# A change to a kernel

A Trainium2 kernel in raw Bass. Each change is traced through the code before it is run; then its result is given, and at the end why.

## The inputs

From the reference program:

~~~python
D_MODEL = 1024
BATCH = 1
SEQ = 512
DEPTH = 2
GRID_W = 64
CTX_LEN = 256
N_Q_HEADS = 8
N_KV_HEADS = 2
GQA_GROUP = N_Q_HEADS // N_KV_HEADS
HEAD_DIM = 128
ATTN_WIDTH = N_Q_HEADS * HEAD_DIM
KV_WIDTH = N_KV_HEADS * HEAD_DIM
ROPE_THETA = 10000.0
ROPE_FREQS = HEAD_DIM // 4
Q_BLOCK = 128
ATTN_SCALE = 1.0 / math.sqrt(HEAD_DIM)
GMLP_WIDTH = D_MODEL
GMLP_GROUPS = 4
GMLP_GROUP_DIM = GMLP_WIDTH // GMLP_GROUPS
CHUNK = 128
CONV_WIDTH = D_MODEL
CONV_KERNEL = 31
CONV_PAD = CONV_KERNEL // 2
N_BRANCHES = 3
D_FF = 4 * D_MODEL
EPS = 1e-6
Q_OFF = 0
K_OFF = Q_OFF + ATTN_WIDTH
V_OFF = K_OFF + KV_WIDTH
GU_OFF = V_OFF + KV_WIDTH
GV_OFF = GU_OFF + GMLP_WIDTH
CG_OFF = GV_OFF + GMLP_WIDTH
GATE_OFF = CG_OFF + 2 * CONV_WIDTH
IN_COLS = GATE_OFF + N_BRANCHES * D_MODEL
DEPTH_2 = 1
HEAD_DIM_2 = 64
GDN_HEADS = 6
GDN_CONV = 4
GDN_CHUNK = 64
GDN_WIDTH = GDN_HEADS * HEAD_DIM_2
NSA_HEADS = 6
NSA_KV_HEADS = 2
NSA_GROUP = NSA_HEADS // NSA_KV_HEADS
CMP_LEN = 32
WINDOW = 512
def setup_inputs(seed=0):
    out = dict(first_inputs(seed))
    for name, value in second_inputs(seed + 1).items():
        if name != "x":
            out[name + "_2"] = value
    return out
def setup_inputs(seed=0):
    import zlib
    import numpy as np
    out = dict(_drawn_inputs(seed))
    spreads = {}
    factors = {'ctx': 4.208,
     'q_norm_g': 8.0,
     'k_norm_g': 8.0,
     'conv_b': 7.147,
     'conv_norm_b': 8.0,
     'norm_mix_2': 5.479,
     'gdn_norm_2': 8.0,
     'nsa_q_norm_2': 8.0,
     'nsa_k_norm_2': 8.0,
     'cmp_pos_2': 6.276,
     'norm_ffn_2': 4.411}
    for name, (base, spread) in spreads.items():
        noise = np.random.default_rng([zlib.crc32(name.encode()), seed]).standard_normal(out[name].shape)
        drawn = base * np.exp(spread * noise) if base else spread * noise
        out[name] = __import__('jax').numpy.asarray(drawn.astype(out[name].dtype))
    for name, factor in factors.items():
        out[name] = (out[name] * factor).astype(out[name].dtype)
    return out
~~~

## The kernel

This version passes the check below. Parts that the changes do not touch are left out, as marked.

~~~python
from contextlib import ExitStack
import numpy as np
import concourse.bass as bass
from concourse import mybir
F32 = mybir.dt.float32
ALU = mybir.AluOpType
ACT = mybir.ActivationFunctionType
AX = mybir.AxisListType
P = 128
DM = 1024
KT = DM // P
TOK, CTX = 512, 256
NALL = TOK + CTX
MT, CT = TOK // P, CTX // P
AT = MT + CT
DEPTH = 2
HEADS, KVH, HD = 8, 2, 128
CONVK = 31
# ... lines 19 to 25 left out
    def __init__(self, sem, per_run, base=0):
        self.sem, self.per_run, self.base = sem, per_run, base
    def at(self, run, n):
        return self.sem, self.base + sum(self.per_run[:run]) + n
class Chain:
    def __init__(self, engine, sem):
        self.engine, self.sem, self.n, self.turn, self.per_turn = engine, sem, 0, 0, 0
    def link(self, instruction):
        instruction.then_inc(self.sem, 1)
        self.n += 1
        self.engine.wait_ge(self.sem, self.n + self.turn)
    def note(self, instruction):
        instruction.then_inc(self.sem, 1)
        self.n += 1
    def meet(self, back=0):
        self.engine.wait_ge(self.sem, self.n - back + self.turn)
    def enter(self, i, steps):
        self.turn, self.entry, self.steps = i * steps, self.n, steps
    def leave(self, turns):
        assert self.n - self.entry == self.steps, (self.n - self.entry, self.steps)
        self.turn, self.n = 0, self.entry + turns * self.steps
def build_program(nc, t, out):
    ctx = ExitStack()
    with ctx:
        def sbuf(name, shape, dt=F32):
            return ctx.enter_context(nc.sbuf_tensor("sb_" + name, shape, dt))
        def semaphore(name):
            return ctx.enter_context(nc.semaphore(name))
        def signal(name, *per_run, after=None):
            if after is not None:
                return Signal(after.sem, per_run, after.base + sum(after.per_run))
            return Signal(semaphore(name), per_run)
# ... lines 58 to 67 left out
        ident = sbuf("ident", [P, P])
# ... lines 69 to 74 left out
        cstate = sbuf("cstate", [P, 384])
# ... lines 76 to 82 left out
        psum = ctx.enter_context(nc.psum_tensor("psum", [P, 8 * 512], F32))
        mods = nc.dram_tensor("mods", (DEPTH, 2, 6 * DM), F32, kind="Internal").ap()
        def bank(b, n=512, at=0):
            return psum[:, b * 512 + at:b * 512 + at + n]
# ... lines 87 to 104 left out
        SN, SG, SY, SQ = 0, 6, 12, 24
# ... lines 106 to 176 left out
        BR = [KT] * (3 * DEPTH)
        s_bg_ps = signal("bg_ps", *BR)
        s_bg_sb = signal("bg_sb", *BR)
        s_bo_ps = signal("bo_ps", *BR)
        s_bo_sb = signal("bo_sb", *BR)
# ... lines 182 to 307 left out
        def mlp_act(fn, act, ch, run, add_pair=None, norm_pair=None):
# ... lines 309 to 338 left out
        def mlp_dve(dve, ch, run, into, early=None, before_last=None, add_pair=None, norm_pair=None):
# ... lines 340 to 343 left out
            def up_sums(e):
# ... lines 345 to 351 left out
                tt(s_[:, 2, :, :], a12, s_[:, 1, :, :], ALU.subtract).then_inc(s_w1_s.sem, 1)
            def token_sums():
# ... lines 354 to 356 left out
                tt(t_[:, 0, :, :], b12, b11, ALU.subtract).then_inc(s_ht_t.sem, 1)
                dve.wait_ge(*s_norm_hi.at(2 * run + 1, n))
                dve.wait_ge(*s_ht_t.at(run, 1))
                tt(t_[:, 1, :, :], b22, t_[:, 0, :, :], ALU.subtract).then_inc(s_ht_t.sem, 1)
                dve.wait_ge(*s_ht_t.at(run, 2))
                tt(t_[:, 2, :, :], t_[:, 1, :, :], b21, ALU.subtract).then_inc(s_ht_t.sem, 1)
                tt(b12, b22, b12, ALU.subtract).then_inc(s_ht_t.sem, 1)
            def down_sums(e):
# ... lines 365 to 371 left out
                tt(t_[:, 2, :, :], t_[:, 1, :, :], b21, ALU.subtract).then_inc(s_w2_t.sem, 1)
            def group_sums(e):
# ... lines 374 to 381 left out
                tt(s_[:, 2, :, :], a12, s_[:, 1, :, :], ALU.subtract).then_inc(s_hid_s.sem, 1)
# ... lines 383 to 461 left out
        def cols(w, c0, r0=0):
            v = w[r0:r0 + DM, :].rearrange("(t p) n -> p t n", p=P)
            return lambda i: v[:, :, bass.ds(c0 + i * COLS, COLS)]
        CH2 = 64
        NCH = TOK // CH2
        H2, D2, KV2 = 6, 64, 2
# ... lines 468 to 471 left out
        PJ_END = MT * PJW
# ... lines 473 to 477 left out
        hflat = ht[:, :, :].rearrange("p a b -> p (a b)")
# ... lines 479 to 484 left out
        conv_in = rc[:, PJ_END:PJ_END + 9 * XW].rearrange("p (c n) -> p c n", c=9)
        conv_out = ra[:, 0:9 * TOK].rearrange("p (c n) -> p c n", c=9)
        pj = rc[:, 0:PJ_END].rearrange("p (t n) -> p t n", t=MT)
# ... lines 488 to 495 stand in the diff
        lt, qkt = by_unit(rc[:, PJ_END:PJ_END + 3072]), by_unit(rc[:, PJ_END + 3072:PJ_END + 6144])
        lm = by_unit(kvflat)
        bt = by_unit(ktflat, 4)
        MASKS = ("prefix", "far", "near", "pair", "pair_t", "l2", "l4", "l8", "l16", "l32", "same", "first", "last")
        mask = {m: xtail[:, i * P:(i + 1) * P] for i, m in enumerate(MASKS)}
        levels = xtail[:, 5 * P:10 * P].rearrange("p (m n) -> p m n", m=5)
# ... lines 502 to 508 stand in the diff
        cmask = gflat[:, 128:256].rearrange("p (t n) -> p t n", t=MT)
        PAIRS = NSAH // 2
        hT = hflat[:, 0:9 * TOK].rearrange("p (g n) -> p g n", g=9)
        kcd = kvflat[:, 0:4 * TOK].rearrange("p (g n) -> p g n", g=4)
# ... lines 513 to 529 left out
        nsq = ring[:, 0, :, :].rearrange("p a b -> p (a b)")[:, 0:MT * 640].rearrange("p (t n) -> p t n", t=MT)
        nprobs = [rb[:, 1024 * i:1024 * (i + 1)].rearrange("p (e n) -> p e n", e=2) for i in range(3)]
        npt = [rb[:, 3072 + 1024 * i:4096 + 1024 * i].rearrange("p (e n) -> p e n", e=2) for i in range(2)]
        bands = rc[:, PJ_END:PJ_END + 1536].rearrange("p (m n) -> p m n", m=12)
        mT = ra[0:D2, 0:2048].rearrange("p (g n) -> p g n", g=4)
        NUNITS = 24
        s_par2 = signal("par2", 16 * 13)
        s_col2_ps = signal("col2_ps", 1)
        s_col2_sb = signal("col2_sb", 1)
        s_cv_ps = signal("cv_ps", 9, after=s_att_s)
        s_cv_sb = signal("cv_sb", 9, after=s_att_e)
        s_pj_ps = signal("pj_ps", 16, after=s_att_t)
        s_pj_sb = signal("pj_sb", 16, after=s_att_pt)
        s_cv_done = signal("cv_done", 9, after=s_att_p)
        s_cv_act = signal("cv_act", 9, after=s_att_sb)
        s_tm_ps = signal("tm_ps", 9, after=s_att_o)
        s_tm_sb = signal("tm_sb", 9, after=s_bg_sb)
# ... lines 547 to 556 stand in the diff
        s_x_cm = signal("x_cm", 40)
        s_bt = signal("bt", 40)
        s_p1_ps = signal("p1_ps", 40)
        s_p1_sb = signal("p1_sb", 40)
# ... lines 561 to 571 stand in the diff
        s_s_up = signal("s_up", 9)
        s_par3 = signal("par3", 16 * 3)
        s_nt_ps = signal("nt_ps", 13)
# ... lines 575 to 609 left out
        def bc(ap, n):
            return ap.unsqueeze(2).to_broadcast([ap.shape[0], ap.shape[1], n])
        def rep(ap, r):
            return ap.unsqueeze(1).to_broadcast([ap.shape[0], r, ap.shape[1]])
        def by_head(ap):
            return ap.rearrange("p (h d) -> p h d", d=D2)
# ... lines 616 to 629 left out
        def second_pool(pool, ch, load):
# ... lines 631 to 652 left out
            pool.wait_ge(*s_nsa_rs.at(0, 1))
            for off, h, gain, at in NORMED:
                for i in range(MT):
# ... lines 656 to 662 stand in the diff
                for br, (off, h, gain, at) in enumerate(NORMED[1:]):
                    k_ = twice(by_head(pj[:, i, off:off + 2 * D2]))
                    g_ = rows2[:, gain:gain + D2].unsqueeze(1).unsqueeze(1).to_broadcast([P, 2, 2, D2])
                    last = pool.tensor_tensor(kdup[:, i, br, :].rearrange("p (h e d) -> p h e d", h=2, e=2), k_, g_,
# ... lines 667 to 669 left out
            pool.wait_ge(*s_s_up.at(0, NCH + 1))
# ... lines 671 to 674 left out
        def second_act(act, ch, fn, root, norm_root, norm_out):
# ... lines 676 to 689 left out
            for c in range(9):
                act.wait_ge(*s_tm_ps.at(0, c + 1))
                fn(qkv2[:, :, c * P:(c + 1) * P], bank(4 + c % 4).rearrange("p (t n) -> p t n", t=MT)).then_inc(s_tm_sb.sem, 1)
            act.wait_ge(*s_sm_dve.at(0, 1))
            fn(small[:, EY, :], small[:, AB, :], ACT.Exp, scale=-1.0).then_inc(s_sm_act.sem, 1)
            fn(rows2[:, R_AL:R_AL + 6], rows2[:, R_AL:R_AL + 6], ACT.Exp).then_inc(s_sm_act.sem, 1)
            fn(small[:, BETA, :].rearrange("p (t h) -> p t h", t=MT), pj[:, :, O_B:O_B + 6], ACT.Sigmoid).then_inc(s_sm_act.sem, 1)
            act.wait_ge(*s_sm_dve.at(0, 2))
            fn(small[:, LN_, :], small[:, UU, :], ACT.Ln).then_inc(s_sm_act.sem, 1)
            act.wait_ge(*s_sm_dve.at(0, 4))
            fn(small[:, EGC, :], small[:, GC, :], ACT.Exp)
            fn(small[:, EKD, :], small[:, KD, :], ACT.Exp)
            fn(glast[:, :, :], glast[:, :, :], ACT.Exp).then_inc(s_sm_act.sem, 1)
            act.wait_ge(*s_sm_dve.at(0, 5))
# ... lines 704 to 729 stand in the diff
                    act.wait_ge(*s_p1_ps.at(0, 8 * level + u + 1))
                    fn(lm[:, u, :, :], bank(u % 2, 384).rearrange("p (h n) -> p h n", h=3)).then_inc(s_p1_sb.sem, 1)
                def turned(u):
# ... lines 733 to 740 left out
                        turned(u - 1)
                if not last_level:
                    turned(7)
# ... lines 744 to 761 stand in the diff
                dst = kcd[:, g, :] if g < 4 else hT[:, g - 4, :]
                fn(dst, bank(g % 4), ACT.Copy, scale=D2 ** -0.5 if 4 <= g < 7 else 1.0).then_inc(s_nt_sb.sem, 1)
            fn(pj[:, :, O_GATE:O_GATE + 18], pj[:, :, O_GATE:O_GATE + 18], ACT.Sigmoid).then_inc(s_sm_act.sem, 1)
# ... lines 765 to 770 left out
            fn(ss[:, SQ:SQ + 24], ss[:, SQ:SQ + 24], ACT.Sqrt, scale=1.0 / D2, bias=eps[:, 0:1]).then_inc(s_sm_act.sem, 1)
            act.wait_ge(*s_sm_dve.at(0, 8))
            fn(ss[0:32, SY:SY + 2], ss[0:32, SY:SY + 2], ACT.Sqrt, scale=1.0 / D2, bias=eps[0:32, 0:1]).then_inc(s_sm_act.sem, 1)
            act.wait_ge(*s_cs_mx.at(0, 1))
            fn(csc, csc, ACT.Exp).then_inc(s_cs_e.sem, 1)
            act.wait_ge(*s_ct_ps.at(0, 1))
            fn(pcT[:, :, :], psum[0:32, 0:3072].rearrange("p (m n) -> p m n", m=24)).then_inc(s_ct_sb.sem, 1)
            def exps(u):
# ... lines 779 to 783 left out
                for e in range(2):
                    at = 2 * (u % 4) + e
                    last = fn(nprobs[u % 3][:, e, 0:n], bank(2 * (u % 2) + e, n), ACT.Exp,
                              bias=red[:, 2 * (u % 2) + e:2 * (u % 2) + e + 1], accum_out=ss[:, SQ + at:SQ + at + 1])
# ... lines 788 to 793 left out
            for u in range(NUNITS):
# ... lines 795 to 799 left out
                fn(npt[u % 2][:, :, 0:n], psum[:, 2048:3072].rearrange("p (e n) -> p e n", e=2)[:, :, 0:n]).then_inc(s_nt2_sb.sem, 1)
# ... lines 801 to 806 left out
            for k in range(2):
                act.wait_ge(*s_yc_ps.at(0, k + 1))
                fn(ycm[:, 6 + k, :], bank(4 + k), ACT.Copy, scale=vflat[:, 36 + k:37 + k]).then_inc(s_y_cm.sem, 1)
# ... lines 810 to 820 left out
        def second_pe(pe, take, turn, norm_turn, product, token_major):
# ... lines 822 to 828 left out
            for c in range(9):
# ... lines 830 to 834 left out
                if c == 1:
# ... lines 836 to 840 left out
                    turn(bank(6, 64), rb[0:64, 2432:2560]).then_inc(s_col2_ps.sem, 1)
# ... lines 842 to 844 left out
            for c in range(9):
# ... lines 846 to 850 left out
                for i in range(MT):
                    last = turn(bank(4 + c % 4, P, i * P), conv_out[:, c, i * P:(i + 1) * P])
# ... lines 853 to 855 left out
            for k, m in enumerate(("prefix", "same", "first", "last")):
                last = pe.matmul(bank(0, 24, 24 * k), mask[m], small[:, G, :], start=True, stop=True)
            last.then_inc(s_gs_ps.sem, 1)
# ... lines 859 to 887 stand in the diff
                for h in range(3):
                    last = turn(bank(u, P, h * P), lm[:, u, h, :])
                last.then_inc(s_lt_ps.sem, 1)
# ... lines 891 to 899 stand in the diff
                    pe.wait_ge(*s_x_cm.at(0, 8 * level + u + 1))
                    if u >= 2:
                        pe.wait_ge(*s_p1_sb.at(0, 8 * level + u - 1))
# ... lines 903 to 914 left out
                for u in range(8):
# ... lines 916 to 920 left out
                    for h in range(3):
                        last = pe.matmul(bank(2 + u % 3, P, h * P), lm[:, u, h, :], xit[:, u, h, :],
# ... lines 923 to 927 left out
                    turn_back(7)
            with pe.Fori(0, 4) as level:
                level_products(level, False)
# ... lines 931 to 969 stand in the diff
            pe.wait_ge(*s_cdup.at(0, 1))
            for g in range(13):
                if g == 4:
# ... lines 973 to 975 left out
                for i in range(MT):
                    last = turn(bank(g % 4, P, i * P), heads_slab(g, i))
# ... lines 978 to 1084 left out
            token_major(s_xw_ps, 0, s_x_mid_part, 4, MT, ycm, (),
                        after=lambda g: norm_turn(5, g - 6, xn_b) if g >= 6 else None)
# ... lines 1087 to 1089 left out
        def second_dve(dve, ch, norm_row, norm_out):
            tt, ts, stt = dve.tensor_tensor, dve.tensor_scalar, dve.scalar_tensor_tensor
            def sm(r):
                return small[:, r, :]
            def th(ap):
                return ap.rearrange("p (t h) -> p t h", t=MT)
            def copy(dst, src_):
                return dve.tensor_copy(dst, src_)
# ... lines 1098 to 1102 left out
            copy(vflat[:, 64:128], bank(6, 64)).then_inc(s_col2_sb.sem, 1)
# ... lines 1104 to 1116 left out
            stt(sm(AB), sm(XA), -1.0, sm(XA), op0=ALU.mult, op1=ALU.max).then_inc(s_sm_dve.sem, 1)
            dve.wait_ge(*s_sm_act.at(0, 1))
            ts(sm(UU), sm(EY), 1.0, None, ALU.add).then_inc(s_sm_dve.sem, 1)
            dve.wait_ge(*s_sm_act.at(0, 4))
            dve.wait_ge(*s_sm_dve.at(0, 2))
            ch.note(stt(sm(EY), sm(UU), 1.0, sm(EY), op0=ALU.subtract, op1=ALU.subtract))
            ch.link(dve.reciprocal(sm(KD), sm(UU)))
            ch.link(tt(sm(EY), sm(EY), sm(KD), ALU.mult))
            ch.link(tt(sm(LN_), sm(LN_), sm(EY), ALU.subtract))
            ch.link(stt(sm(LN_), sm(XA), 0.0, sm(LN_), op0=ALU.max, op1=ALU.add))
            ch.link(tt(th(sm(G)), th(sm(LN_)), rep(rows2[:, R_AL:R_AL + 6], MT), ALU.mult))
# ... lines 1128 to 1134 stand in the diff
            for i in range(MT):
                sq = ra[:, 768 * i:768 * (i + 1)]
                ch.link(tt(sq, qkv2[:, i, 0:768], qkv2[:, i, 0:768], ALU.mult))
                last = dve.tensor_reduce(ss[:, SQ + 12 * i:SQ + 12 * i + 12], by_head(sq), AX.X, ALU.add)
                ch.note(last) if i < MT - 1 else last.then_inc(s_sm_dve.sem, 1)
            dve.wait_ge(*s_sm_act.at(0, 6))
            ch.link(dve.reciprocal(rstd[:, SQ:SQ + 48], ss[:, SQ:SQ + 48]))
            for i in range(MT):
                q_ = rstd[:, SQ + 12 * i:SQ + 12 * i + 6]
                ch.link(ts(q_, q_, D2 ** -0.5, None, ALU.mult))
                last = tt(by_head(qkv2[:, i, 0:768]), by_head(qkv2[:, i, 0:768]),
                          bc(rstd[:, SQ + 12 * i:SQ + 12 * i + 12], D2), ALU.mult)
                ch.link(last) if i < MT - 1 else last.then_inc(s_qk2.sem, 1)
            dve.wait_ge(*s_qk2.at(0, 1))
            for i in range(MT):
                a = slice(6 * i, 6 * i + 6)
                ch.link(tt(by_head(kbe[:, i, :]), by_head(qkv2[:, i, 384:768]), bc(small[:, BETA, a], D2), ALU.mult))
                ch.link(tt(by_head(kbe[:, i, :]), by_head(kbe[:, i, :]), bc(small[:, EGC, a], D2), ALU.mult))
# ... lines 1153 to 1168 stand in the diff
            last.then_inc(s_qd2.sem, 1)
            dve.wait_ge(*s_nsa_sq.at(0, 1))
            dve.tensor_reduce(nss.rearrange("p (t h) -> p t h", t=MT), nsq.rearrange("p t (h d) -> p t h d", d=D2),
                              AX.X, ALU.add).then_inc(s_nsa_ss.sem, 1)
            dve.wait_ge(*s_lq.at(0, 8))
            for u in range(8):
                dve.wait_ge(*s_lt_sb.at(0, u + 1))
                ch.note(tt(xit[:, u, :, :], lt[:, u, :, :], rep(mask["pair_t"], 3), ALU.mult))
                ch.link(tt(xi[:, u, :, :], lm[:, u, :, :], rep(mask["pair"], 3), ALU.mult))
                ch.note(tt(xit[:, u, :, :], rep(ident[:, :], 3), xit[:, u, :, :], ALU.subtract))
                tt(xi[:, u, :, :], rep(ident[:, :], 3), xi[:, u, :, :], ALU.subtract).then_inc(s_x_cm.sem, 1)
            dve.wait_ge(*s_x_cm.at(0, 8))
            dve.wait_ge(*s_lt_sb.at(0, 8))
            with dve.Fori(0, 5) as level:
                def part(u):
                    if u >= 4:
                        dve.wait_ge(*s_p1_ps.at(0, 8 * level + u - 3))
                    tt(bt[:, u % 4, :, :], lt[:, u, :, :],
                           levels[:, level, :].unsqueeze(1).to_broadcast([P, 3, P]), ALU.mult).then_inc(s_bt.sem, 1)
                for u in range(4):
                    part(u)
                for u in range(8):
# ... lines 1191 to 1193 left out
                    tt(xit[:, u, :, :], xit[:, u, :, :], bank(2 + u % 3, 384).rearrange("p (h n) -> p h n", h=3),
                           ALU.subtract).then_inc(s_xx_sb.sem, 1)
            dve.wait_ge(*s_xx_sb.at(0, 40))
            dve.wait_ge(*s_p1_ps.at(0, 40))
            for i in range(MT):
                last = tt(by_head(kdec[:, i, :]), by_head(qkv2[:, i, 384:768]), bc(small[:, EKD, 6 * i:6 * i + 6], D2),
                          ALU.mult)
# ... lines 1201 to 1224 stand in the diff
                dve.wait_ge(*s_nt_sb.at(0, 2 + 2 * s))
                for par in range(2):
                    r = slice(D2 * par, D2 * par + D2)
# ... lines 1228 to 1235 left out
            for i in range(MT):
# ... lines 1237 to 1239 left out
                ch.note(last) if i < MT - 1 else last.then_inc(s_sm_dve.sem, 1)
            dve.wait_ge(*s_sm_act.at(0, 9))
            ch.link(dve.reciprocal(rstd[:, SQ:SQ + 24], ss[:, SQ:SQ + 24]))
            for i in range(MT):
# ... lines 1244 to 1247 left out
                ch.note(last) if i < MT - 1 else last.then_inc(s_sm_dve.sem, 1)
            dve.wait_ge(*s_hct_ps.at(0, 1))
            copy(hidT[:, :, :], bank(5, 256).rearrange("p (k n) -> p k n", k=2)).then_inc(s_hct_sb.sem, 1)
# ... lines 1251 to 1253 left out
            dve.tensor_reduce(ss[0:32, SY:SY + 2], by_head(ctmp), AX.X, ALU.add).then_inc(s_sm_dve.sem, 1)
# ... lines 1255 to 1262 left out
            copy(ckT[:, :, :], bank(7, 96).rearrange("p (g n) -> p g n", g=3)).then_inc(s_ckt_sb.sem, 1)
# ... lines 1264 to 1271 left out
            tt(sc, sc, bc(rstd[:, SQ + 24:SQ + 48], KEYS), ALU.subtract).then_inc(s_cs_mx.sem, 1)
# ... lines 1273 to 1282 left out
            tt(sc, sc, bc(rstd[:, SQ:SQ + 24], KEYS), ALU.mult).then_inc(s_cs_p.sem, 1)
            def peak(u):
                i, g, br = nsa[u]
                two = pair_banks(u)
# ... lines 1287 to 1291 left out
                ts(red[:, 2 * (u % 2):2 * (u % 2) + 2], r_, -1.0, None, ALU.mult).then_inc(s_ns_mx.sem, 1)
# ... lines 1293 to 1331 left out
        def _(sp):
            loaded = [0]
            def fetch(src, freed, width=COLS, sixteen=False, four=False):
# ... lines 1335 to 1338 left out
                dst = ring[:, slot, :, 0:width]
                if sixteen:
                    dst = ring[:, slot, :, :].rearrange("p a b -> p (a b)").rearrange("p (t n) -> p t n", t=16)
                if four:
                    dst = down_block(slot)
                sp.dma_start(dst, src).then_inc(wl[slot], 16)
# ... lines 1345 to 1406 left out
        def _(pool):
            ch = Chain(pool, chain_sem["pool"])
            def load(dst, src, name):
                pool.dma_start(dst, src).then_inc(name.sem, 16)
# ... lines 1411 to 1416 left out
            def late_load(k):
                l, block = late_source(k)
                w, _, _, bias = late_at(k)
# ... lines 1420 to 1436 left out
            for l in range(DEPTH):
# ... lines 1438 to 1463 left out
                for b in range(3):
                    run = 3 * l + b
                    for j in range(KT):
                        pool.wait_ge(*s_bo_sb.at(run, j + 1))
# ... lines 1468 to 1500 left out
        def _(act):
            ch = Chain(act, chain_sem["act"])
            def fn(out_, in_, f=ACT.Copy, **kw):
                return act.activation(out_, in_, f, **kw)
            def root(at, n, width, name):
                fn(ss[:, at:at + n], ss[:, at:at + n], ACT.Sqrt, scale=1.0 / width, bias=eps[:, 0:1]).then_inc(name.sem, 1)
# ... lines 1507 to 1509 left out
            def norm_out(run, part, k):
# ... lines 1511 to 1513 left out
                for j in range(4):
                    last = fn(ht[:, j, i * P:(i + 1) * P], bank(2 * (k % 2), P, j * P), ACT.Identity,
                              scale=fused[:, part, j, v:v + 1], bias=modc[:, 2 * part, j, v:v + 1])
# ... lines 1517 to 1521 left out
            def drain(name, l, out_name, out_of, base, f, after=None):
# ... lines 1523 to 1529 left out
            def attention(l):
                us = units(l)
                def exps(u):
# ... lines 1533 to 1536 left out
                    fn(probs[u % 3][:, 0:nk * P], bank(2 * (u % 2), nk * P), ACT.Exp,
                           scale=HD ** -0.5, bias=red[:, u % 2:u % 2 + 1],
                           accum_out=red[:, 2 + u % 2:3 + u % 2]).then_inc(s_att_e.sem, 1)
                heads = [u for u in range(len(us)) if us[u][4]]
                def head(o):
                    h, col = us[heads[o]][0:2]
# ... lines 1543 to 1567 left out
            def conv_silu(l):
                for j in range(KT):
                    act.wait_ge(*s_normed.at(l, j + 1))
                    for v, (a, m) in enumerate(streams(l)):
                        last = fn(u_cm[:, j, a:a + m], conv_slot(j, v * (TOK + 2 * PAD), m), ACT.Silu,
                                  scale=vec[:, j, CONVK + 3:CONVK + 4], bias=vec[:, j, CONVK + 4:CONVK + 5])
                    last.then_inc(s_conv_cm.sem, 1)
            def gates_out(l, b, j):
                run = 3 * l + b
                act.wait_ge(*s_bg_ps.at(run, j + 1))
# ... lines 1578 to 1591 left out
            for l in range(DEPTH):
# ... lines 1593 to 1627 left out
                for h in range(HEADS + KVH):
                    act.wait_ge(*s_qk_ps.at(l, h + 1))
                    dst = q_cm[:, h, :] if h < HEADS else kt[:, h - HEADS, :]
# ... lines 1631 to 1637 left out
                drain(s_cgb_ps, l, s_cgb_sb, lambda j, v, a, m: conv_slot(j + 1, PAD + v * (TOK + 2 * PAD), m),
                      4, ACT.Sigmoid)
                for b in range(3):
                    run = 3 * l + b
                    for c in range(2):
# ... lines 1643 to 1655 left out
                        for j in range(4 * c, 4 * c + 4):
# ... lines 1657 to 1663 left out
                            last.then_inc(s_bo_sb.sem, 1)
# ... lines 1665 to 1690 left out
        def _(pe):
# ... lines 1692 to 1697 left out
            def turn(out_, in_):
                k = in_.shape[0]
                return pe.transpose(out_, in_, ident[0:k, 0:k])
# ... lines 1701 to 1766 left out
            def attention(l):
                us = units(l)
                heads = [u for u in range(len(us)) if us[u][4]]
                def scores(u):
                    h, col, _, tiles, _ = us[u]
# ... lines 1772 to 1783 left out
                def head(u):
                    h, col, _, tiles, _ = us[u]
# ... lines 1786 to 1814 left out
            for l in range(DEPTH):
# ... lines 1816 to 1845 left out
                for b in range(2):
                    token_major(s_qkv_ps, l, s_qkv_sb, b * n, n, ht, [s_cols_ready.at(l, 1)] if b == 0 else (),
                                after=qkv_late)
# ... lines 1849 to 1852 left out
                channel_major(s_gu_ps, l, s_gu_sb, 2, 0, ht, l, [s_vec_sb.at(0, 1)] if l else (),
                              after=(lambda j: late(LATE0 + j)) if l == 0 else None)
# ... lines 1855 to 1886 left out
                for b, rhs in enumerate((u_cm, q_cm, u_cm)):
# ... lines 1888 to 1896 left out
                    for c in range(2):
                        if b == 2 and c:
                            pass
                        elif b == 2:
                            channel_major(s_bg_ps, run, s_bg_sb, 1, 4, ht, l, [s_bg_sb.at(run - 1, KT), s_mean_sb.at(l, 1)])
                            slot = take()
                            for j in range(4, KT):
# ... lines 1904 to 1906 left out
                                product(4 + 2 * (j % 2), slot, j % 4, ht, streams(l)).then_inc(s_bg_ps.sem, 1)
# ... lines 1908 to 1932 left out
                pe.wait_ge(*s_bo_sb.at(3 * l + 2, KT))
                token_major(s_y_ps, l, s_y_sb, n, n, acc, (),
                            after=lambda g: norm_turn(2 * l + 1, g - n - 2, y_tm) if g >= n + 2 else None)
# ... lines 1936 to 1940 left out
        def _(dve):
            ch = Chain(dve, chain_sem["dve"])
            tt, ts, stt = dve.tensor_tensor, dve.tensor_scalar, dve.scalar_tensor_tensor
            def reciprocal(at, n):
                ch.link(dve.reciprocal(rstd[:, at:at + n], ss[:, at:at + n]))
            def norm_row(run, i, k, rows):
                dve.wait_ge(*s_norm_rms.at(run, k + 1))
                reciprocal(SN + i, 1)
                ts(rows[:, i, :], x[:, i, :], rstd[:, SN + i:SN + i + 1], None, ALU.mult).then_inc(s_norm_xn.sem, 1)
# ... lines 1950 to 1970 left out
            def softmax(l):
                us = units(l)
                def peak(u):
# ... lines 1974 to 1976 left out
                    ts(red[:, u % 2:u % 2 + 1], red[:, 6 + u % 2:7 + u % 2], -(HD ** -0.5), None, ALU.mult).then_inc(s_att_mx.sem, 1)
                peak(0)
                peak(1)
                for u in range(len(us)):
# ... lines 1981 to 1984 left out
                    ts(pr, pr, red[:, 4 + u % 2:5 + u % 2], None, ALU.mult).then_inc(s_att_p.sem, 1)
                    if u + 2 < len(us):
                        peak(u + 2)
            def normalise_heads(l):
# ... lines 1989 to 1993 left out
                for u, (b, i) in enumerate(tiles):
                    heads = 4 if b < 2 else KVH
# ... lines 1996 to 2008 left out
                    def halves(ap):
# ... lines 2010 to 2019 left out
            def convolve(l):
                n = TOK if NT[l] == MT else GW - 2 * PAD
                halves = ((0, n // 2), (n // 2, n - n // 2))
# ... lines 2023 to 2066 left out
            def late_row(k):
                _, _, row, bias = late_at(k)
# ... lines 2069 to 2075 left out
            for l in range(DEPTH):
# ... lines 2077 to 2098 left out
                for b in range(3):
                    for i in range(n if b < 2 else AT):
                        dve.wait_ge(*s_qkv_sb.at(l, g + 1))
                        heads = 4 if b < 2 else KVH
# ... lines 2103 to 2151 left out
                def add_pair(q):
                    two = [rc[:, (1 + k) * DM:(2 + k) * DM] for k in range(2)]
# ... lines 2154 to 2188 left out
    same = i // 64 == j // 64
# ... lines 2190 to 2225 left out
~~~

## The check

Each version is built for the chip and then run in the instruction-level simulator with its race detector on. The run must end, and the outputs must be finite and agree with the reference within bounds. A version can fail by a data race, a semaphore race, a deadlock, NaN or inf, wrong values, a read of memory that it has not written, or a refusal by the build. The simulator fills memory that was never written with NaN and refuses most reads of bytes that still belong to an earlier tile.

## Change 1, to the kernel above

~~~diff
--- before.py
+++ after.py
@@ -488,8 +488,11 @@
         qkv2 = rb[:, 0:MT * QKV].rearrange("p (t n) -> p t n", t=MT)
         kbe = rb[:, MT * QKV:MT * QKV + 1536].rearrange("p (t n) -> p t n", t=MT)
         kdec = ktflat.rearrange("p (t n) -> p t n", t=MT)
-        qT = hflat[0:D2, 0:3072].rearrange("p (h n) -> p h n", h=H2)
-        kT = hflat[0:D2, 3072:6144].rearrange("p (h n) -> p h n", h=H2)
+        HP = H2 // 2
+        qT = hflat[:, 0:HP * TOK].rearrange("p (g n) -> p g n", g=HP)
+        kT = hflat[:, HP * TOK:2 * HP * TOK].rearrange("p (g n) -> p g n", g=HP)
+        def one_head(ap, h, i):
+            return ap[D2 * (h % 2):D2 * (h % 2) + D2, h // 2, i * P:(i + 1) * P]
         def by_unit(ap, n=8):
             return ap.rearrange("p (u h n) -> p u h n", u=n, h=3)
         xi, xit = by_unit(ra[:, 0:3072]), by_unit(ra[:, 3072:6144])
@@ -502,7 +505,7 @@
         NSM = 12
         small = xtail[:, 13 * P:13 * P + NSM * 24].rearrange("p (r n) -> p r n", r=NSM)
         XA, AB, EY, UU, G, GC, NGC, KD, EGC, EKD, LN_, BETA = range(NSM)
-        state = cstate[0:D2, :]
+        state = cstate[:, :].rearrange("p (g d) -> p g d", g=HP)
         glast = sbuf("glast", [P, 2, 24])
         R_AL, R_DT, R_GN, R_QN, R_KN, R_CM = 0, 6, 16, 80, 144, 336
         cneg = gflat[:, 0:128].rearrange("p (t n) -> p t n", t=MT)
@@ -547,10 +550,11 @@
         s_sm_dve = signal("sm_dve", 16)
         s_sm_act = signal("sm_act", 16)
         s_gs_ps = signal("gs_ps", 1)
-        s_h2_ps = signal("h2_ps", 18, after=s_bg_ps)
-        s_h2_sb = signal("h2_sb", 18, after=s_bo_sb)
+        s_h2_ps = signal("h2_ps", 9, after=s_bg_ps)
+        s_h2_sb = signal("h2_sb", 9, after=s_bo_sb)
         s_dec_ps = signal("dec_ps", 8, after=s_bo_ps)
         s_dec_sb = signal("dec_sb", 8)
+        s_dec_m = signal("dec_m", 8)
         s_lq = signal("lq", 8, after=s_att_mx)
         s_lt_ps = signal("lt_ps", 8, after=s_sv_ps)
         s_lt_sb = signal("lt_sb", 8)
@@ -561,11 +565,13 @@
         s_xx_ps = signal("xx_ps", 40)
         s_xx_sb = signal("xx_sb", 40)
         s_xt_ps = signal("xt_ps", 32)
-        s_wu_ps = signal("wu_ps", 8)
-        s_w_sb = signal("w_sb", 8)
-        s_u_sb = signal("u_sb", 8)
+        s_wu_ps = signal("wu_ps", MT)
+        s_w_sb = signal("w_sb", MT)
+        s_u_sb = signal("u_sb", MT)
         s_vs_ps = signal("vs_ps", 8)
         s_vn = signal("vn", 8)
+        s_qs_ps = signal("qs_ps", 8)
+        s_kv_ps = signal("kv_ps", 8)
         s_o2_ps = signal("o2_ps", 8)
         s_o2_sb = signal("o2_sb", 8)
         s_oi_sb = signal("oi_sb", 8)
@@ -656,7 +662,7 @@
                     p_ = by_head(pj[:, i, off:off + h * D2])
                     last = pool.tensor_tensor(p_, p_, bc(nrs[:, 10 * i + at:10 * i + at + h], D2), ALU.mult)
             ch.link(last)
-            pool.wait_ge(*s_wu_ps.at(0, 8))
+            pool.wait_ge(*s_wu_ps.at(0, MT))
             for i in range(MT):
                 q_ = by_head(pj[:, i, O_Q:O_Q + 384])
                 pool.tensor_tensor(q_, q_, rep(rows2[:, R_QN:R_QN + D2], 6), ALU.mult)
@@ -704,26 +710,19 @@
             fn(ss[:, SQ:SQ + 48], ss[:, SQ:SQ + 48], ACT.Sqrt, bias=eps[:, 0:1]).then_inc(s_sm_act.sem, 1)
             def heads_out(g):
                 act.wait_ge(*s_h2_ps.at(0, g + 1))
-                dst = (qT, kT, qT)[g // 6][:, g % 6, :]
-                fn(dst, bank(g % 4)[0:D2, :]).then_inc(s_h2_sb.sem, 1)
-            for g in range(12):
+                fn((qT, kT, qT)[g // HP][:, g % HP, :], bank(g % 4)).then_inc(s_h2_sb.sem, 1)
+            for g in range(2 * HP):
                 heads_out(g)
             for u in range(8):
-                i, h0 = u // 2, 3 * (u % 2)
-                act.wait_ge(*s_dec_ps.at(0, u + 1))
-                for h in range(3):
-                    at = 6 * i + h0 + h
-                    fn(lm[:, u, h, :], bank(4 * (u % 2), P, h * P), ACT.Exp, scale=-1.0,
-                       bias=small[:, GC, at:at + 1])
-                    last = fn(qkt[:, u, h, :], bank(4 * (u % 2) + 1, P, h * P), ACT.Exp,
-                              bias=small[:, NGC, at:at + 1])
-                last.then_inc(s_dec_sb.sem, 1)
+                act.wait_ge(*s_dec_m.at(0, u + 1))
+                fn(lm[:, u, :, :], lm[:, u, :, :], ACT.Exp, scale=-1.0)
+                fn(qkt[:, u, :, :], qkt[:, u, :, :], ACT.Exp).then_inc(s_dec_sb.sem, 1)
             for u in range(8):
                 act.wait_ge(*s_lt_ps.at(0, u + 1))
                 fn(lt[:, u, :, :], bank(u, 384).rearrange("p (h n) -> p h n", h=3)).then_inc(s_lt_sb.sem, 1)
             act.wait_ge(*s_nsa_ss.at(0, 1))
             fn(nss, nss, ACT.Sqrt, scale=1.0 / D2, bias=eps[:, 0:1]).then_inc(s_nsa_rt.sem, 1)
-            for g in range(12, 18):
+            for g in range(2 * HP, 3 * HP):
                 heads_out(g)
             def level_evictions(level, last_level):
                 def first(u):
@@ -744,18 +743,17 @@
             with act.Fori(0, 4) as level:
                 level_evictions(level, False)
             level_evictions(4, True)
-            for u in range(8):
-                i, h0 = u // 2, 3 * (u % 2)
-                act.wait_ge(*s_wu_ps.at(0, u + 1))
-                fn(kT[:, h0:h0 + 3, i * P:(i + 1) * P],
-                       bank(2 * (u % 2), 384)[0:D2, :].rearrange("p (h n) -> p h n", h=3)).then_inc(s_w_sb.sem, 1)
+            for i in range(MT):
+                act.wait_ge(*s_wu_ps.at(0, i + 1))
+                fn(kT[:, :, i * P:(i + 1) * P],
+                   bank(2 * (i % 2), 384).rearrange("p (g n) -> p g n", g=HP)).then_inc(s_w_sb.sem, 1)
             for i in range(MT):
                 last = fn(cdup[:, i, :].rearrange("p (h e d) -> p h e d", h=4, e=2),
                           twice(by_head(pj[:, i, O_KV:O_KV + 4 * D2])))
             last.then_inc(s_cdup.sem, 1)
             for c in range(NCH):
                 i, r = c // 2, slice(CH2 * (c % 2), CH2 * (c % 2) + CH2)
-                act.wait_ge(*s_o2_ps.at(0, c + 1))
+                act.wait_ge(*s_qs_ps.at(0, c + 1))
                 fn(qkv2[r, i, 0:384], bank(1 + c % 2, 384)[r, :]).then_inc(s_o2_sb.sem, 1)
             for g in range(13):
                 act.wait_ge(*s_nt_ps.at(0, g + 1))
@@ -859,29 +857,28 @@
             def heads_cm(g):
                 if g >= 4:
                     pe.wait_ge(*s_h2_sb.at(0, g - 3))
-                at = (0, 384, 0)[g // 6] + (g % 6) * D2
+                at = (0, 384, 0)[g // HP] + (g % HP) * P
                 for i in range(MT):
-                    last = turn(bank(g % 4, P, i * P)[0:D2, :], qkv2[:, i, at:at + D2])
+                    last = turn(bank(g % 4, P, i * P), qkv2[:, i, at:at + P])
                 last.then_inc(s_h2_ps.sem, 1)
             pe.wait_ge(*s_qk2.at(0, 1))
-            for g in range(12):
+            for g in range(2 * HP):
                 heads_cm(g)
-            pe.wait_ge(*s_h2_sb.at(0, 12))
+            pe.wait_ge(*s_h2_sb.at(0, 2 * HP))
             pe.wait_ge(*s_tm_sb.at(0, 9))
             for u in range(8):
-                i, h0, b0 = u // 2, 3 * (u % 2), 4 * (u % 2)
+                i, h0 = u // 2, 3 * (u % 2)
                 if u >= 2:
-                    pe.wait_ge(*s_lq.at(0, u - 1))
+                    pe.wait_ge(*s_dec_m.at(0, u - 1))
+                if u >= 3:
+                    pe.wait_ge(*s_lq.at(0, u - 2))
                 for h in range(3):
                     at = 6 * i + h0 + h
-                    gb = small[:, G, at:at + 1].to_broadcast([P, P])
-                    for b, m in ((0, "far"), (1, "near")):
-                        pe.matmul(bank(b0 + b, P, h * P), gb, mask["prefix"], start=True, stop=False)
-                        pe.matmul(bank(b0 + b, P, h * P), ident[:, :], mask[m], start=False, stop=True)
-                    k_ = kT[:, h0 + h, i * P:(i + 1) * P]
-                    pe.matmul(bank(b0 + 2, P, h * P), k_, k_, start=True, stop=True)
-                    last = pe.matmul(bank(b0 + 3, P, h * P), k_, qT[:, h0 + h, i * P:(i + 1) * P],
-                                     start=True, stop=True)
+                    pe.matmul(bank(u % 2, P, h * P), small[:, G, at:at + 1].to_broadcast([P, P]), mask["prefix"],
+                              start=True, stop=True)
+                    k_ = one_head(kT, h0 + h, i)
+                    pe.matmul(bank(2 + 2 * (u % 3), P, h * P), k_, k_, start=True, stop=True)
+                    last = pe.matmul(bank(3 + 2 * (u % 3), P, h * P), k_, one_head(qT, h0 + h, i), start=True, stop=True)
                 last.then_inc(s_dec_ps.sem, 1)
             pe.wait_ge(*s_lq.at(0, 8))
             for u in range(8):
@@ -891,9 +888,9 @@
             pe.wait_ge(*s_qd2.at(0, 1))
             pe.wait_ge(*s_x_cm.at(0, 8))
             pe.wait_ge(*s_lt_sb.at(0, 8))
-            for g in range(12, 18):
+            for g in range(2 * HP, 3 * HP):
                 heads_cm(g)
-            pe.wait_ge(*s_h2_sb.at(0, 18))
+            pe.wait_ge(*s_h2_sb.at(0, 3 * HP))
             def level_products(level, last_level):
                 def first(u):
                     pe.wait_ge(*s_bt.at(0, 8 * level + u + 1))
@@ -931,39 +928,40 @@
             level_products(4, True)
             pe.wait_ge(*s_xx_sb.at(0, 40))
             pe.wait_ge(*s_vb2.at(0, 1))
-            for u in range(8):
-                i, h0 = u // 2, 3 * (u % 2)
-                if u >= 2:
-                    pe.wait_ge(*s_w_sb.at(0, u - 1))
-                    pe.wait_ge(*s_u_sb.at(0, u - 1))
-                for h in range(3):
-                    at = (h0 + h) * D2
-                    pe.matmul(bank(2 * (u % 2), P, h * P)[0:D2, :], kbe[:, i, at:at + D2], xit[:, u, h, :],
-                              start=True, stop=True)
-                    last = pe.matmul(bank(2 * (u % 2) + 1, D2, h * D2), xit[:, u, h, :],
+            for i in range(MT):
+                if i >= 2:
+                    pe.wait_ge(*s_w_sb.at(0, i - 1))
+                    pe.wait_ge(*s_u_sb.at(0, i - 1))
+                for h in range(H2):
+                    at, u = h * D2, 2 * i + h // 3
+                    pe.matmul(bank(2 * (i % 2), P, h // 2 * P)[D2 * (h % 2):D2 * (h % 2) + D2, :],
+                              kbe[:, i, at:at + D2], xit[:, u, h % 3, :], start=True, stop=True)
+                    last = pe.matmul(bank(2 * (i % 2) + 1, D2, at), xit[:, u, h % 3, :],
                                      qkv2[:, i, 768 + at:768 + at + D2], start=True, stop=True)
                 last.then_inc(s_wu_ps.sem, 1)
-            pe.wait_ge(*s_w_sb.at(0, 8))
-            pe.wait_ge(*s_u_sb.at(0, 8))
+            pe.wait_ge(*s_w_sb.at(0, MT))
+            pe.wait_ge(*s_u_sb.at(0, MT))
             for c in range(NCH):
                 i, r0 = c // 2, CH2 * (c % 2)
                 r, col = slice(r0, r0 + CH2), slice(c * CH2, (c + 1) * CH2)
                 pe.wait_ge(*s_s_up.at(0, c + 1))
-                for h in range(H2):
-                    last = pe.matmul(bank(0, D2, h * D2)[r, :], kT[:, h, col], state[:, h * D2:(h + 1) * D2],
-                                     start=True, stop=True)
+                for g in range(HP):
+                    last = pe.matmul(bank(0, P, g * P)[r, :], kT[:, g, col], state[:, g, :], start=True, stop=True)
                 last.then_inc(s_vs_ps.sem, 1)
-                pe.wait_ge(*s_vn.at(0, c + 1))
                 if c >= 2:
                     pe.wait_ge(*s_oi_sb.at(0, c - 1))
+                for g in range(HP):
+                    last = pe.matmul(bank(1 + c % 2, P, g * P)[r, :], qT[:, g, col], state[:, g, :],
+                                     start=True, stop=True)
+                last.then_inc(s_qs_ps.sem, 1)
+                pe.wait_ge(*s_vn.at(0, c + 1))
+                for g in range(HP):
+                    last = pe.matmul(bank(3, P, g * P), kdec[r, i, g * P:(g + 1) * P],
+                                     qkv2[r, i, 768 + g * P:768 + (g + 1) * P], start=True, stop=True)
+                last.then_inc(s_kv_ps.sem, 1)
                 for h in range(H2):
-                    vn = qkv2[r, i, 768 + h * D2:768 + (h + 1) * D2]
-                    pe.matmul(bank(3, D2, h * D2)[0:D2, :], kdec[r, i, h * D2:(h + 1) * D2], vn,
-                              start=True, stop=True)
-                    pe.matmul(bank(1 + c % 2, D2, h * D2)[r, :], qT[:, h, col], state[:, h * D2:(h + 1) * D2],
-                              start=True, stop=True)
-                    last = pe.matmul(bank(4 + c % 2, D2, h * D2)[r, :], qkt[r, 2 * i + h // 3, h % 3, r0:r0 + CH2], vn,
-                                     start=True, stop=True)
+                    last = pe.matmul(bank(4 + c % 2, D2, h * D2)[r, :], qkt[r, 2 * i + h // 3, h % 3, r0:r0 + CH2],
+                                     qkv2[r, i, 768 + h * D2:768 + (h + 1) * D2], start=True, stop=True)
                 last.then_inc(s_o2_ps.sem, 1)
             pe.wait_ge(*s_oi_sb.at(0, NCH))
             pe.wait_ge(*s_s_up.at(0, NCH + 1))
@@ -1128,7 +1126,6 @@
             ts(sm(G), sm(G), -1.0, None, ALU.mult).then_inc(s_sm_dve.sem, 1)
             dve.wait_ge(*s_gs_ps.at(0, 1))
             ch.note(copy(sm(GC), bank(0, 24)))
-            ch.note(ts(sm(NGC), bank(0, 24), -1.0, None, ALU.mult))
             ch.link(copy(glast[:, :, :], bank(0, 48, 48).rearrange("p (a n) -> p a n", a=2)))
             tt(sm(KD), bank(0, 24, 24), sm(GC), ALU.subtract).then_inc(s_sm_dve.sem, 1)
             dve.wait_ge(*s_tm_sb.at(0, 9))
@@ -1153,16 +1150,29 @@
                 last = tt(by_head(qkv2[:, i, 768:1152]), by_head(qkv2[:, i, 768:1152]), bc(small[:, BETA, a], D2),
                           ALU.mult)
                 ch.note(last) if i < MT - 1 else last.then_inc(s_vb2.sem, 1)
+            def exponents(u):
+                i, h0 = u // 2, 3 * (u % 2)
+                dve.wait_ge(*s_dec_ps.at(0, u + 1))
+                for h in range(3):
+                    at = 6 * i + h0 + h
+                    for dst, m in ((lm, "far"), (qkt, "near")):
+                        last = stt(dst[:, u, h, :], bank(u % 2, P, h * P), small[:, GC, at:at + 1], mask[m],
+                                   op0=ALU.subtract, op1=ALU.add)
+                last.then_inc(s_dec_m.sem, 1)
+            exponents(0)
+            exponents(1)
             for u in range(8):
                 i, h0 = u // 2, 3 * (u % 2)
                 dve.wait_ge(*s_dec_sb.at(0, u + 1))
                 for h in range(3):
                     at = 6 * i + h0 + h
-                    ch.note(stt(lm[:, u, h, :], bank(4 * (u % 2) + 2, P, h * P), small[:, BETA, at:at + 1],
+                    ch.note(stt(lm[:, u, h, :], bank(2 + 2 * (u % 3), P, h * P), small[:, BETA, at:at + 1],
                                 lm[:, u, h, :], op0=ALU.mult, op1=ALU.mult))
-                three = bank(4 * (u % 2) + 3, 384).rearrange("p (h n) -> p h n", h=3)
+                three = bank(3 + 2 * (u % 3), 384).rearrange("p (h n) -> p h n", h=3)
                 tt(qkt[:, u, :, :], three, qkt[:, u, :, :], ALU.mult).then_inc(s_lq.sem, 1)
-            dve.wait_ge(*s_h2_ps.at(0, 12))
+                if u + 2 < 8:
+                    exponents(u + 2)
+            dve.wait_ge(*s_h2_ps.at(0, 2 * HP))
             for i in range(MT):
                 q_ = by_head(qkv2[:, i, 0:384])
                 last = tt(q_, q_, bc(small[:, EGC, 6 * i:6 * i + 6], D2), ALU.mult)
@@ -1201,24 +1211,30 @@
             ch.link(last)
             dve.wait_ge(*s_nsa_rt.at(0, 1))
             dve.reciprocal(nrs, nss).then_inc(s_nsa_rs.sem, 1)
-            for u in range(8):
-                i, h0 = u // 2, 3 * (u % 2)
-                dve.wait_ge(*s_wu_ps.at(0, u + 1))
-                copy(qkv2[:, i, 768 + h0 * D2:768 + (h0 + 3) * D2], bank(2 * (u % 2) + 1, 192)).then_inc(s_u_sb.sem, 1)
-            dve.wait_ge(*s_u_sb.at(0, 8))
-            dve.memset(state[:, :], 0.0).then_inc(s_s_up.sem, 1)
+            for i in range(MT):
+                dve.wait_ge(*s_wu_ps.at(0, i + 1))
+                copy(qkv2[:, i, 768:1152], bank(2 * (i % 2) + 1, 384)).then_inc(s_u_sb.sem, 1)
+            dve.wait_ge(*s_u_sb.at(0, MT))
+            dve.memset(cstate[:, :], 0.0).then_inc(s_s_up.sem, 1)
             for c in range(NCH):
                 i, r0 = c // 2, CH2 * (c % 2)
                 r = slice(r0, r0 + CH2)
                 dve.wait_ge(*s_vs_ps.at(0, c + 1))
                 v_ = qkv2[r, i, 768:1152]
                 tt(v_, v_, bank(0, 384)[r, :], ALU.subtract).then_inc(s_vn.sem, 1)
+                dve.wait_ge(*s_qs_ps.at(0, c + 1))
+                dve.wait_ge(*s_s_up.at(0, c + 1))
+                halves = [(slice(D2 * e, D2 * e + D2), slice(6 * i + e, 6 * i + 6, 2)) for e in range(2)]
+                for q, heads in halves:
+                    ch.note(tt(state[q, :, q], state[q, :, q], bc(glast[q, c % 2, heads], D2), ALU.mult))
+                dve.wait_ge(*s_kv_ps.at(0, c + 1))
+                ch.meet()
+                for q, heads in halves:
+                    last = tt(state[q, :, q], state[q, :, q], bank(3, 384).rearrange("p (g d) -> p g d", g=HP)[q, :, q],
+                              ALU.add)
+                last.then_inc(s_s_up.sem, 1)
+                dve.wait_ge(*s_o2_sb.at(0, c + 1))
                 dve.wait_ge(*s_o2_ps.at(0, c + 1))
-                dve.wait_ge(*s_s_up.at(0, c + 1))
-                ch.link(tt(by_head(state[:, :]), by_head(state[:, :]),
-                           bc(glast[0:D2, c % 2, 6 * i:6 * i + 6], D2), ALU.mult))
-                tt(state[:, :], state[:, :], bank(3, 384)[0:D2, :], ALU.add).then_inc(s_s_up.sem, 1)
-                dve.wait_ge(*s_o2_sb.at(0, c + 1))
                 tt(qkv2[r, i, 0:384], qkv2[r, i, 0:384], bank(4 + c % 2, 384)[r, :], ALU.add).then_inc(s_oi_sb.sem, 1)
             ch.link(dve.memset(ra[:, 0:2048].rearrange("p (r n) -> p r n", n=KEYS)[:, :, KEYS - 1:KEYS], 0.0))
             for s in range(2):
~~~

### Trace

1. Hunks in order.
- qT/kT: from `hflat[0:D2, ...]`, six heads, to `hflat[:, 0:3072]`, three slabs of two heads; `one_head` added, `HP` = 3.
- `state`: all of `cstate` as [128, 3, 128].
- Signals: h2 18 to 9; wu/w/u 8 to 4; new `s_dec_m`, `s_qs_ps`, `s_kv_ps`.
- Pool: wait on `s_wu_ps` 8 becomes MT.
- ACT: six-plus-three `heads_out`; decay becomes two whole-unit Exps after `s_dec_m`; W eviction per tile; `s_qs_ps` gates the scan copy.
- PE: paired transposes; mask matmuls gone; banks 0-1 and 2-7 for decay; W/U per tile; paired scan.
- DVE: NGC dropped; `exponents`; U copy per tile; state update on diagonal blocks.

2. Layout. `at = (0, 384, 0)[g // HP] + (g % HP) * P` gives 0, 128, 256, 384, 512, 640, then 0, 128, 256. Transposing 128 columns puts head 2g on partitions 0-63 and head 2g+1 on 64-127, which is what `one_head` picks with `D2 * (h % 2)` and `h // 2`. Columns end at 3072, inside the 6144 used before. The upper partitions are newly used: does anything live there? `hT`, the other printed view, already covers all 128 partitions and is written only after the scan. Views in the left-out lines are not visible.

3. h2 counts. Banks are g % 4. At g=4 PE waits `s_h2_sb` 1, at g=5 it waits 2, and 2*HP = 6 is waited for before the decay. At g=6 (bank 2) the wait is 3, already met; banks 2, 3 and 0 were last used by the lt transposes, closed by `pe.wait_ge(*s_lt_sb.at(0, 8))`. The last, g=8, makes 9 of 9. DVE scales q in place after `s_h2_ps` 6, when g=0..5 have read qkv2; g=6..8 follow `s_qd2`. The `after=` bases are sums, and none is taken after a signal whose count became smaller, so the bases stay consistent.

4. Decay arithmetic. Before: lm = exp(GC - (prefix + far)), qkt = exp(prefix + near - GC). Now stt writes (bank - GC) + mask, then Exp with scale -1.0 for lm and +1 for qkt. The results are the same. Operands: one PSUM tensor, one SBUF tensor, one [P,1] scalar, all starting at partition 0. The Trainium skill allows a VectorE instruction one PSUM tensor input, so this is legal.

5. Do "far" and "near", once read by PE, reach DVE loaded? The loading lines are left out. No wait was removed from PE ahead of these reads, and PE used both masks in this same block, so whatever covered their load precedes `s_dec_ps`. DVE reads them after `dve.wait_ge(*s_dec_ps.at(0, u + 1))`. GC is written earlier on DVE and met by the following `ch.link`, whose note count simply loses one.

6. First writes of lm and qkt by DVE instead of ACT. qkt lies over conv_in; DVE has waited `s_tm_sb` 9, after the convolution was transposed. ACT's own earlier work on those bytes precedes its `s_h2_sb` 6, which PE awaited before `s_dec_ps`. Ordered.

7. Decay banks and progress.
- Unit 0: banks 0, 2, 3; unit 1: 1, 4, 5; unit 2: 0, 6, 7 after `s_dec_m` 1, so DVE has finished bank 0.
- Unit 3: 1, 2, 3 after `s_dec_m` 2 and `s_lq` 1, which frees unit 0's banks 2 and 3.
- Unit 7: 1, 4, 5 after `s_dec_m` 6 and `s_lq` 5 (unit 4, also banks 4 and 5).
- At the start banks 0-3 are free by h2_sb 6 and 4-7 by tm_sb 9.

Could it deadlock? DVE runs exponents(0), (1), lq 1, exponents(2). exponents(2) needs PE unit 2, which needs only dec_m 1. exponents(3) needs unit 3: dec_m 2 and lq 1, both given. exponents(7) runs after lq 6 and needs unit 7: dec_m 6 and lq 5. No cycle. ACT's first Exp carries no increment, but ACT is strict FIFO and the second carries `s_dec_sb`.

8. Row tiles: heads 0 and 1 of a unit use K rows 0-63 and 64-127 and both write bank 2 in different columns. The Trainium skill's PSUM page says different row tiles may not access one bank at once. Are the two adjacent? The order is kk(h), kq(h), then the prefix matmul with K=128, then kk(h+1). The full-height matmul occupies every row group and matmuls start and complete in program order, so the two half-height writes do not overlap.

9. W and U. i=0: banks 0, 1; i=1: 2, 3; i=2 waits `s_w_sb` 1 and `s_u_sb` 1; i=3 waits 2. W of head h goes to partitions 64*(h%2), columns (h//2)*128, so ACT's view with g=HP matches kT. Across six heads both halves of all three slabs are written before the 384-column read. Each matmul is alone in its group with start=True, and clearing bits leaves data intact. U uses `xit[:, 2 * i + h // 3, h % 3, :]`, the right unit. DVE overwrites v of tile i only after all six products. Pool's MT is the full count again.

10. Scan algebra. `memset(cstate[:, :], 0.0)` zeroes all blocks and only `state[q, :, q]` is updated, so off-diagonal blocks stay zero. `kT[:, g, col]` against `state[:, g, :]` therefore gives two independent heads in columns g*128. Bank 3 receives full 128 by 128 products, of which only the diagonal blocks are read. `slice(6 * i + e, 6 * i + 6, 2)` for i=0, e=1 is 1, 3, 5: three heads, matching g. glast was copied and exponentiated on all partitions. Its upper half is newly read and is right if the "first" and "last" masks fill every column; the mask construction is left out.

11. Scan ordering.
- c=0: s_up 1, vs into bank 0[0:64], qs into bank 1, ACT copies after qs_ps 1; DVE subtracts, vn 1; kv into bank 3; o2 into bank 4. DVE multiplies state after qs_ps 1 (both PE reads done), meets its chain, adds after kv_ps 1, s_up 2.
- c=2: PE waits oi_sb 1, whose DVE add followed o2_sb 1, so banks 1 and 4 are free. Bank 0 was released by vn, bank 3 by s_up.
- c=7: s_up reaches 9, oi reaches 8.

PE at c+1 starts on s_s_up c+2, given before DVE waits on o2_ps, and any wait there on oi_sb c is met by DVE's chunk c-1: no cycle. DVE's add and ACT's copy use different banks from PE's running writes.

12. A weakened wait: `s_s_up` 9 used to follow the last `s_o2_ps`; now it follows only kv_ps 8. Pool does `pool.wait_ge(*s_s_up.at(0, NCH + 1))` and then lines that are left out. Could they overwrite qkt or v while the last o2 runs? The printed candidates for late loads, `bands` at PJ_END..+1536 and `cneg`/`cmask` in gflat, miss qkt (PJ_END+3072 on) and qkv2 in rb. The targets themselves are not shown, so this stays a residual risk. PE's own later work also waits `s_oi_sb` 8.

13. Three more semaphores against the 256 on the core, of which some are reserved: the total cannot be formed.

14. Weighing: the algebra, counts and bank rotation all hold in the printed lines. The riskiest new access is the early state update, closed by `dve.wait_ge(*s_qs_ps.at(0, c + 1))`, with `s_kv_ps` guarding bank 3. Residual risks are Pool's weakened `s_s_up` wait (a data race) and the semaphore total. A pass is forecast.

Verdict before the run: it passes the check (chance of passing: 83 in 100).

### Result

The version failed with a data race.

~~~text
PsumBankConflict: PSUM bank conflict (core 0): PE WRITE(psum) and the earlier PE WRITE(psum) both use PSUM bank 2, partitions 0-31, and nothing orders them: the earlier instruction is PE instruction #5410 and engine PE is only synchronized with PE instructions through #5408. PSUM collision: two Tensor Engine matmuls from different row tiles (stationary operands at SBUF partitions 0 and 64, tiling mode 64x128) write the same PSUM bank quadrant (partitions 0-127 and 0-127) without ordering. The PE array runs different row tiles of one tiling mode concurrently; on trn2 this is NRT error 1004 (PSUM_COLLISION) at 4 or more fp32 columns per matmul and silently wrong sums at 1-2 columns.
Prior Instruction I-10180 :  PE Matmult out=[dt.float32@psum_set+1024:[[4096, 128], [1, 128]]] in=[dt.float32@sb_ht_set+1536:[[6144, 64], [1, 128]], dt.float32@sb_ht_set+1536:[[6144, 64], [1, 128]]] start_tensor_calc=True stop_tensor_calc=True tile_size=(64, 128) tile_position=(0, 0) 
Current Instruction I-10183 :  PE Matmult out=[dt.float32@psum_set+1152:[[4096, 128], [1, 128]]] in=[dt.float32@sb_ht_set+394752:[[6144, 64], [1, 128]], dt.float32@sb_ht_set+394752:[[6144, 64], [1, 128]]] start_tensor_calc=True stop_tensor_calc=True tile_size=(64, 128) tile_position=(64, 0) 
~~~

## Trying a fix

The message sets I-10180 against I-10183: kk of heads 0 and 1 of unit 0. Both write bank 2, at offsets 1024 and 1152. Their operands start at sb_ht 1536 (partition 0) and 394752 = 64 * 6144 + 1536 (partition 64), so they are row tiles (0, 0) and (64, 0). Change 1 set this off through `one_head(kT, h0 + h, i)`; every head used to start at partition 0. Between them stand only kq and the prefix matmul, without a wait. Step 8 took queue order past a full-height matmul as enough, but it is no completion wait. The kq products in bank 3 repeat the slip. A repair can give each row tile its own bank or add waits. Banks by head parity need none: two heads' kk and kq fill 512 columns. In the scan, bank 3 changes row tile only after `s_s_up`, and banks 4 and 5 each keep one row tile.

~~~diff
--- before.py
+++ after.py
@@ -878,6 +878,7 @@
                               start=True, stop=True)
                     k_ = one_head(kT, h0 + h, i)
-                    pe.matmul(bank(2 + 2 * (u % 3), P, h * P), k_, k_, start=True, stop=True)
-                    last = pe.matmul(bank(3 + 2 * (u % 3), P, h * P), k_, one_head(qT, h0 + h, i), start=True, stop=True)
+                    b, o = 2 + 2 * (u % 3) + (h0 + h) % 2, 2 * (h // 2) * P
+                    pe.matmul(bank(b, P, o), k_, k_, start=True, stop=True)
+                    last = pe.matmul(bank(b, P, o + P), k_, one_head(qT, h0 + h, i), start=True, stop=True)
                 last.then_inc(s_dec_ps.sem, 1)
             pe.wait_ge(*s_lq.at(0, 8))
@@ -1167,8 +1168,9 @@
                 for h in range(3):
                     at = 6 * i + h0 + h
-                    ch.note(stt(lm[:, u, h, :], bank(2 + 2 * (u % 3), P, h * P), small[:, BETA, at:at + 1],
+                    b, o = 2 + 2 * (u % 3) + (h0 + h) % 2, 2 * (h // 2) * P
+                    ch.note(stt(lm[:, u, h, :], bank(b, P, o), small[:, BETA, at:at + 1],
                                 lm[:, u, h, :], op0=ALU.mult, op1=ALU.mult))
-                three = bank(3 + 2 * (u % 3), 384).rearrange("p (h n) -> p h n", h=3)
-                tt(qkt[:, u, :, :], three, qkt[:, u, :, :], ALU.mult).then_inc(s_lq.sem, 1)
+                    last = tt(qkt[:, u, h, :], bank(b, P, o + P), qkt[:, u, h, :], ALU.mult)
+                last.then_inc(s_lq.sem, 1)
                 if u + 2 < 8:
                     exponents(u + 2)
~~~

Even heads now write only banks 2, 4, 6 and odd heads only 3, 5, 7, so no bank sees two row tiles. Offsets reach 3 * 128 + 128 = 512, one bank. Each unit keeps its two banks, so the `s_lq` waits still free them, and that semaphore still counts eight. DVE reads the same offsets that PE writes. What remains is what the early stop hid: the weakened `s_s_up` wait in Pool, the scan's state update and the unseen lines. Chance of passing: 82 in 100.

The patched version passed the check.

The run confirms that banks chosen by head parity clear the conflict and that no other fault shows in this check; the patched version was not run on a chip. The patch cures the fault without adding a wait. It gives up the single whole-unit query multiply on DVE, now three per-head ones, and keeps the rest of the change. The key and query placements were tested together, so neither is proven alone.

## Why change 1 failed

The deciding rule is in the message and on the PSUM page of the Trainium skill: different row tiles may not write one bank at the same time, and software must order them. The checker does not count the full-height prefix matmul as that order.

On a chip, row tiles of one mode colliding is measured (error 1004). Whether an interposed 128-row matmul separates them was not run.

The trace in hindsight. Step 8 went wrong. It found the right rows, bank and rule, then closed with "matmuls start and complete in program order, so the two half-height writes do not overlap". In-order start and completion does not mean that one finishes before the next starts. The Trainium skill's TensorE page has row tiles running concurrently about 4 ns apart while still completing in order, and has one matmul's drain overlap the next one's fill. That the prefix matmul's occupancy of all row groups keeps the writes apart was assumed. The printed PE loop shows no wait between h=0 and h=1.

Step 14 carried the error on: it called the early state update the riskiest new access, left the row tiles out of the residual risks and forecast a pass. The bank rotation between units that it cites does hold, and the repair keeps it; the fault lies within one unit. The `s_s_up` doubt of step 12 is untouched by the repair, and the patched version passes with that wait as it stands.

To carry over. When packing heads onto both partition halves makes neighbouring K=64 matmuls of one tiling mode use different row tiles, check that no two of them from different row tiles write one PSUM bank and quadrant without a wait or an explicit drain between. Program order on TensorE, even with a full-height matmul between, should not be taken as that order.
